# A change to a kernel

A Trainium2 kernel in raw Bass. Each change is traced through the code before it is run; then its result is given, and at the end why.

## The inputs

From the reference program:

~~~python
D_MODEL = 1024
BATCH = 1
SEQ = 512
DEPTH = 2
HEAD_DIM = 64
PLE_DIM = 256
GRID_W = 64
ROPE_THETA = 10000.0
RMS_EPS = 1e-6
D_FF = 2816
A_HEADS = 12
A_KV_HEADS = 4
A_GROUP = A_HEADS // A_KV_HEADS
A_RADIUS = 128
B_PAIRS = ((128, 1), (512, 4), (2048, 16))
B_SLOTS = 4
B_HEADS = B_SLOTS * len(B_PAIRS)
C_HEADS = D_MODEL // HEAD_DIM
NA_KH = 8
NA_KW = 16
A_Q = A_HEADS * HEAD_DIM
A_KV = A_KV_HEADS * HEAD_DIM
B_W = B_HEADS * HEAD_DIM
AB_IN = A_Q + 2 * A_KV + 3 * B_W
AB_OUT = A_Q + B_SLOTS * HEAD_DIM
C_IN = 3 * C_HEADS * HEAD_DIM
C_OUT = C_HEADS * HEAD_DIM
N_EVEN = (DEPTH + 1) // 2
N_ODD = DEPTH // 2
NEG_INF = -1e30
DEPTH_2 = 1
NORM_EPS = 1e-6
RWKV_HEADS = 8
RWKV_HEAD = 64
RWKV_W = RWKV_HEADS * RWKV_HEAD
DECAY_LORA = 64
ICLR_LORA = 64
GATE_LORA = 128
VRES_LORA = 32
RWKV_LN_EPS = 64e-5
N_DIR = 2
RWKV_COLS = 3 * RWKV_W + N_DIR * DECAY_LORA + N_DIR * ICLR_LORA + GATE_LORA
POOL_WINDOWS = (2, 4, 8, 16)
POOL_GROUPS = len(POOL_WINDOWS)
ATT_HEADS = 8
def setup_inputs(seed=0):
    out = dict(first_inputs(seed))
    for name, value in second_inputs(seed + 1).items():
        if name != "x":
            out[name + "_2"] = value
    return out
def setup_inputs(seed=0):
    import zlib
    import numpy as np
    out = dict(_drawn_inputs(seed))
    spreads = {}
    factors = {'norm_mix': 2.787,
     'sink_a': 64.0,
     'norm_ple': 3.532,
     'rwkv_w2_2': 4.778,
     'rwkv_k_k_2': 14.415,
     'rwkv_k_a_2': 2.777,
     'rwkv_ln_w_2': 3.422,
     'rwkv_ln_b_2': 7.748,
     'q_norm_2': 8.0,
     'k_norm_2': 8.0,
     'norm_ffn_2': 3.205}
    for name, (base, spread) in spreads.items():
        noise = np.random.default_rng([zlib.crc32(name.encode()), seed]).standard_normal(out[name].shape)
        drawn = base * np.exp(spread * noise) if base else spread * noise
        out[name] = __import__('jax').numpy.asarray(drawn.astype(out[name].dtype))
    for name, factor in factors.items():
        out[name] = (out[name] * factor).astype(out[name].dtype)
    return out
~~~

## The kernel

This version passes the check below. Parts that the changes do not touch are left out, as marked.

~~~python
import math
from contextlib import ExitStack
import numpy as np
import concourse.bass as bass
from concourse import mybir
F32 = mybir.dt.float32
F32R = mybir.dt.float32r
ALU = mybir.AluOpType
ACT = mybir.ActivationFunctionType
AX_X = mybir.AxisListType.X
P = 128
S = 512
# ... lines 13 to 33 left out
SIGNALS = {kind: sem for sem, kinds in {
    "rwkv_sums": "kk_sum kk_spread low ysum bonus_sum ysq_sum y_spread g_sum",
    "rwkv_curves": "shift_a y_scaled kk_raw kk_sq kk_root lora_wd lora_gd low_sigmoid decay_in decay_ex grow iclr_mix ex_kept in_kept bonus_in ysq ysq_sum_out",
    "rwkv_vectors": "shift_sum shift_own omka kk_max kk_inv kk bt shift_b shifted scan cum_ex cum_in rt kk_iclr al key ktl "
                    "kk_late key_late al_late bt_late ktl_late rt_late bon_first "
                    "bon ysum_out bonus_sum_out y_inv y_normed rwkv_out",
    "rwkv_spare": "raw_edge v_edge ptc bonus_prod y_bonus",
    "chunk_sums": "chunk_sum state_clear",
# ... lines 42 to 51 stand in the diff
    def __init__(self, nc, ctx):
        self.nc, self.ctx = nc, ctx
        self.sems, self.raised, self.value = {}, {}, {}
        self.counting = True
    def sem(self, kind):
        if kind not in self.sems:
            self.sems[kind] = self.ctx.enter_context(self.nc.semaphore(kind))
        return self.sems[kind]
    def up(self, kind, *key, also=(), by=1):
        kind, key = SIGNALS.get(kind, kind), (kind, *key)
        n = self.raised.get(kind, 0) + by
        self.raised[kind] = n
        if self.counting:
            self.value.update({name: (kind, n) for name in (key, *also)})
        assert self.value[key] == (kind, n) or by == 16, key
        return self.sem(kind)
    def at(self, *name):
        if not name or (self.counting and name not in self.value):
            return None, 0
        kind, n = self.value[name]
        return self.sem(kind), n
class Mute:
    def then_inc(self, sem, by=1):
        return self
# ... lines 76 to 83 left out
    def wait_ge(self, sem, n):
        if sem is not None and self.passed.get(id(sem), 0) < n:
            self.passed[id(sem)] = n
            self.e.wait_ge(sem, n)
class Quiet(Lane):
    def wait_ge(self, sem, n):
        pass
# ... lines 91 to 95 left out
        before = self.freed.get(i, ())
# ... lines 97 to 103 left out
    def of(self, *key):
        return self.items[self.place[key]]
# ... lines 106 to 111 left out
def at(w, *ix):
    return each(lambda p: p[:, ix[0], :] if len(ix) == 1 else p[:, ix[0], ix[1], :], w)
# ... lines 114 to 136 left out
    def __init__(self, nc, at, made=None):
        self.nc, self.at, self.made = nc, at, [] if made is None else made
    def buf(self, n, name, dtype=F32):
        self.made.append(name)
        t = self.nc.alloc_sbuf_tensor_at(f"{name}{len(self.made)}", [P, n], dtype, offset=SBUF_AT + 4 * self.at)
        self.at += -(-n // 8) * 8
        return t[:, :]
# ... lines 144 to 154 left out
def plan_memory(k):
    a = Arena(k.nc, 0)
    k.ident, k.ones, k.bones, k.rot1, k.rot2 = (a.buf(P, "const") for _ in range(5))
# ... lines 158 to 213 left out
    work = a.copy()
# ... lines 215 to 239 left out
    m.DT, m.offT, m.Y, m.ZT, m.G, m.V1 = (b.buf(512, n) for n in ("DT_W", "offT", "Y2_Y8", "Y4_ZT", "G", "QtW"))
# ... lines 241 to 247 left out
    k.wide += [far.buf(2 * SLOT, "slot")]
# ... lines 249 to 292 left out
    b.at = early.at + 2176
# ... lines 294 to 305 left out
    a = top.copy()
    m = k.ex = Kernel()
    b = a.copy()
    m.hn_hi, m.hn_lo = (a.buf(4096, n, F32R).rearrange("p (i f) -> p i f", i=4) for n in ("hn_hi", "hn_lo"))
    m.ys = [b.pair("ys", 1024) for _ in range(4)]
    g = a.copy()
# ... lines 312 to 317 stand in the diff
    assert a.at <= z.at
    a = z.copy()
    m.xn_all = a.buf(KT * 512, "xe")
    m.xn = [m.xn_all[:, i * 512:(i + 1) * 512] for i in range(KT)]
    m.router, m.fold, m.iota, m.slotcol = a.buf(256, "router"), a.buf(16, "fold"), a.buf(64, "iota"), a.buf(8, "slotcol")[:, 0:1]
    m.sels = a.buf(1024, "sels")
    m.slotT = a.buf(512, "slotT")
    b = a.copy()
    m.lT, m.work, m.eq, m.ones5 = (a.buf(512, n) for n in ("logitT", "topk", "eq", "onesf"))
    m.onehot = [b.buf(512, "onehot", F32R) for _ in range(4)]
    m.hn_full = a.copy().buf(4096, "hn_full").rearrange("p (i f) -> p i f", i=4)
# ... lines 329 to 331 left out
    once.insert(0, Arena(k.nc, a.at - 4096, a.made).buf(2 * SLOT, "slot"))
# ... lines 333 to 335 left out
    m.hT = [token_area.buf(1024, "hT") for _ in range(2)] + [h_area.buf(1024, "hT") for _ in range(2)]
    m.gain = h_area.buf(1024, "gain")
    assert a.at <= SBUF_END - 4 * SLOT
    k.wide += [far.buf(2 * SLOT, "slot"), m.xn_all] + once
# ... lines 340 to 377 left out
def plan_weights(k):
    k.order, k.first = weight_order(k.ins)
    slots, place, held = [0, 1], {}, {2: ("bonus_prod", 3), 3: ("bonus_prod", 3),
                                      4: ("h", "n10", 7), 5: ("h", "n10", 7), 6: ("turned_xe", 7), 7: ("turned_xe", 7),
# ... lines 382 to 384 left out
    for b, (src, n, split) in enumerate(k.order):
        if b == k.first["g2_pool"]:
            slots = [2, 3] + slots
# ... lines 388 to 393 left out
        if b == k.first["w2_gate"] + 6:
            slots = [2] + slots
        if b == k.first["exp"] + 2:
            slots = [10, 11, 4, 5, 6, 7, 8, 9] + slots
        if b == k.first["exp"] + 6:
            slots = [i for i in slots if i < 8]
# ... lines 400 to 415 left out
def slot(k, b):
# ... lines 417 to 424 left out
def sp_weights(k, upto):
    sp, L = k.sp, k.led
    while k.brought < min(upto, len(k.order)):
        b = k.brought
        src, n, split = k.order[b]
# ... lines 430 to 435 left out
        sp.e.dma_start(dst, src).then_inc(L.up(f"w_in{i}", b, by=16, also=[("w_in", b)]), 16)
        k.brought += 1
def act_weight(k, b):
    if b not in k.part_of:
        return
    act, L = k.act, k.led
    act.wait_ge(*L.at("w_in", b))
    act.wait_ge(*L.at(*k.part_of[b][1]))
    act.e.activation(part(k, b)[0], slot(k, b), ACT.Copy).then_inc(L.up("w_hi", b))
def dve_weight(k, b):
    if b not in k.part_of:
        return
    dve, L = k.dve, k.led
    hi, lo = part(k, b)
    dve.wait_ge(*L.at("w_hi", b))
    dve.e.tensor_tensor(lo, slot(k, b), hi.bitcast(F32), ALU.subtract).then_inc(L.up("w_lo", b))
def pe_norm(k, nm):
    pe, L = k.pe, k.led
    bank, freed = k.banks.take(("norm", nm), ("root", nm))
# ... lines 455 to 458 left out
    pool, L = k.pool, k.led
# ... lines 460 to 464 left out
def act_norm(k, nm, i, gain=None, x=None, free=(), by_column=False):
    act, L = k.act, k.led
# ... lines 467 to 472 left out
    if gain:
        act.wait_ge(*L.at(*free))
        src, dst = (from_rows(k.h[i]), by_cols(x[i][0])) if by_column else (k.h[i], x[i][0])
        act.e.activation(dst, src, ACT.Copy, scale=vec(k, gain, i)).then_inc(L.up("x_hi", nm, i))
def dve_norm(k, nm, i, gain, x, by_column=False):
    dve, L = k.dve, k.led
    dve.wait_ge(*L.at("x_hi", nm, i))
    src, hi, lo = k.h[i], x[i][0].bitcast(F32), x[i][1]
    if by_column:
        src, hi, lo = from_rows(src), by_cols(hi), by_cols(lo)
    dve.e.scalar_tensor_tensor(out=lo, in0=src, scalar=vec(k, gain, i), in1=hi, op0=ALU.mult,
                               op1=ALU.subtract).then_inc(L.up("x_lo", nm, i))
def act_root(k, nm, free=(), by_column=False):
    act, L = k.act, k.led
    act.wait_ge(*L.at("squares_in", nm))
    act.wait_ge(*L.at(*free))
    src, dst = k.banks.of("norm", nm)[:, :], k.rstd
    if by_column:
        src, dst = from_rows(src), by_cols(dst)
    act.e.activation(dst, src, ACT.Sqrt, scale=1.0 / D, bias=k.eps).then_inc(L.up("root", nm))
    k.sq_last = ("squares_in", nm)
def dve_root(k, nm):
    dve, L = k.dve, k.led
    dve.wait_ge(*L.at("root", nm))
    dve.e.reciprocal(k.rstd, k.rstd).then_inc(L.up("rstd", nm))
def pe_idle(k, name, n, ready, weights, moving):
    pe, e, L = k.pe, k.pe.e, k.led
    pe.wait_ge(*L.at(*ready))
    bank, freed = k.banks.take(("idle", name), ("idle", name))
    pe.wait_ge(*L.at(*freed))
    for i in range(n):
        last = e.matmul(bank[:, 0:moving.shape[-1]], weights, moving, start=True, stop=True)
    last.then_inc(L.up("idle", name))
def pe_ffn(k, f, nm, nx):
    pe, e, L = k.pe, k.pe.e, k.led
# ... lines 508 to 519 left out
        up, freed = k.banks.take(("up", f, m), ("up_scaled", f, m))
# ... lines 521 to 529 left out
        bank, freed = k.banks.take(("down", f, m), ("h", nx, m))
# ... lines 531 to 540 left out
def act_ffn(k, f, nm, nx, gain):
    act, e, L = k.act, k.act.e, k.led
    hid, sg, b0, d0 = k.ffn_hid[f], k.ffn_sg, k.first[f"gu{f}"], k.first[f"dn{f}"]
    for m in range(FF):
# ... lines 545 to 552 left out
        e.activation(hid[m][0], g, ACT.Copy).then_inc(L.up("hid_hi", f, m))
# ... lines 554 to 559 left out
    dve, e, L = k.dve, k.dve.e, k.led
# ... lines 561 to 572 left out
        e.tensor_tensor(u, k.banks.of("up", f, m)[:, :], k.rstd, ALU.mult).then_inc(L.up("up_scaled", f, m))
# ... lines 574 to 587 left out
    pe, e, L = k.pe, k.pe.e, k.led
# ... lines 589 to 607 left out
    pe, e, L = k.pe, k.pe.e, k.led
    bank, freed = k.banks.take(("rot", st, m), ("rot_sin", st, m))
# ... lines 610 to 613 left out
    pool, L = k.pool, k.led
# ... lines 615 to 618 left out
    sp, L, m = k.sp, k.led, k.ab
# ... lines 620 to 627 left out
    dve, L, m = k.dve, k.led, k.ab
# ... lines 629 to 637 left out
    pe, e, L = k.pe, k.pe.e, k.led
    bank, freed = k.banks.take(("rT", st, 0), ("rT", st, 0))
# ... lines 640 to 645 left out
        last = e.transpose(bank[:, i * P:(i + 1) * P], part, k.ident)
# ... lines 647 to 649 left out
    bank, freed = k.banks.take(("rT", st, 1), ("rT", st, 1))
    pe.wait_ge(*L.at(*freed))
    for i in range(4):
        last = e.transpose(bank[:, i * P:(i + 1) * P], cls(k.rstd)[:, i, :], k.ident)
    last.then_inc(L.up("rstd_turned", st, 1))
def dve_rstd_turn(k, st, rT):
    dve, L = k.dve, k.led
# ... lines 657 to 660 left out
    pe, e, L = k.pe, k.pe.e, k.led
# ... lines 662 to 664 left out
        bank, freed = k.banks.take(("v", st, g, i), ("v_out", st, g, i))
# ... lines 666 to 672 left out
def act_values(k, st, g, width, dst, rcol, turned=1):
    act, e, L = k.act, k.act.e, k.led
    for i in range(4):
        act.wait_ge(*L.at("v", st, g, i))
        act.wait_ge(*L.at("rT", st, turned))
        e.activation(dst(i), k.banks.of("v", st, g, i)[:, 0:width], ACT.Copy, scale=rcol(i)).then_inc(L.up("v_out", st, g, i))
# ... lines 679 to 681 left out
    pe, e, L = k.pe, k.pe.e, k.led
# ... lines 683 to 732 left out
def act_attention(k, st, m, units):
    act, e, L = k.act, k.act.e, k.led
    n = len(units)
    for t in range(n + 6):
        if 0 <= t - 6 < n:
# ... lines 738 to 741 left out
            e.activation(m.rb[s % 3], k.banks.of("pv", st, s)[:, P:2 * P], ACT.Copy).then_inc(L.up("inv_out", st, s))
        if 0 <= t - 4 < n:
# ... lines 744 to 747 left out
            for g in range(0, nb, 4):
                c = min(4, nb - g) * P
                act.wait_ge(*L.at("turned", st, s, 0, g))
                e.activation(m.pt[s % 2][0][:, g * P:g * P + c], k.banks.of("turn", st, s, 0, g)[:, 0:c],
                             ACT.Copy).then_inc(L.up("probsT_a", st, s, g, also=[("probsT_a", st, s)]))
        if 0 <= t - 2 < n:
# ... lines 754 to 756 left out
            for par in range(2):
                sc = m.sc[s % len(m.sc)][par]
                src = sc[:, 0:w] if u["mask"] else k.banks.of("scores", st, s, par, 0)[:, 0:w]
                if not u["mask"] and s >= len(m.sc):
                    act.wait_ge(*L.at("turned", st, s - len(m.sc), par))
                e.activation(sc[:, 0:w], src, ACT.Exp, bias=stat[:, 4 + par:5 + par], accum_out=stat[:, 6 + par:7 + par]).then_inc(
# ... lines 763 to 767 left out
    pool, L = k.pool, k.led
# ... lines 769 to 775 left out
    dve, e, L = k.dve, k.dve.e, k.led
# ... lines 777 to 860 left out
def act_classes(k):
    act, e, L, m = k.act, k.act.e, k.led, k.ab
    act.wait_ge(*L.at("roped", "ab", 19))
    for j in range(KT):
        e.activation(f4(m.xc[j][0]), cls(k.xa[j][0].bitcast(F32)), ACT.Copy).then_inc(L.up("class_hi", "ab", j))
def pool_classes(k):
    pool, e, L, m = k.pool, k.pool.e, k.led, k.ab
# ... lines 868 to 870 left out
def sp_ab(k):
    sp, e, L = k.sp, k.sp.e, k.led
    m, ins = k.ab, k.ins
    sp.wait_ge(*L.at("down", 0, 7))
    for dst, src in ((m.cos, ins["rope1"][0]), (m.sin, ins["rope1"][1])):
        e.dma_start(dst, src).then_inc(L.up("rope_in", "ab", 0, by=16, also=[("rope_in", "ab", 1)]), 16)
    for dst, src in ((m.ma, ins["mask_a"]), (m.mb1, ins["mask_b1"]), (m.mb23, ins["mask_b23"]),
                     (m.sink, ins["sink_a"].to_broadcast([P, 12]))):
        e.dma_start(dst, src).then_inc(L.up("mask_in", "ab", by=16), 16)
# ... lines 880 to 905 left out
    dve, e, L, m, b = k.dve, k.dve.e, k.led, k.ab, k.first
# ... lines 907 to 936 left out
    pe, e, L = k.pe, k.pe.e, k.led
# ... lines 938 to 941 left out
        bank, freed = k.banks.take(("out", st, m), ("h", nx, m))
# ... lines 943 to 948 left out
    act, L = k.act, k.led
# ... lines 950 to 960 left out
def act_scaled(k, nm, i, gain):
    act, L = k.act, k.led
    act.e.activation(k.ex.xn[i], k.h[i], ACT.Copy, scale=vec(k, gain, i)).then_inc(L.up("h_scaled", nm, i))
def dve_out(k, st, nx, b0, gain, x):
    dve, e, L = k.dve, k.dve.e, k.led
# ... lines 966 to 995 left out
def act_edges(k, nm):
    act, e, L, m = k.act, k.act.e, k.led, k.c
    for j in range(KT):
        act.wait_ge(*L.at("x_lo", nm, j))
        e.activation(m.xe[j][0].rearrange("p (a t) -> p a t", a=2), key_tile(k.xa[j][0].bitcast(F32), 0), ACT.Copy).then_inc(
            L.up("edge_hi", "c", j))
def pool_edges(k, nm):
    pool, e, L, m = k.pool, k.pool.e, k.led, k.c
# ... lines 1004 to 1010 left out
    sp, e, L = k.sp, k.sp.e, k.led
# ... lines 1012 to 1041 left out
    dve, e, L, m, b = k.dve, k.dve.e, k.led, k.c, k.first
# ... lines 1043 to 1058 left out
    sp, e, L = k.sp, k.sp.e, k.led
# ... lines 1060 to 1063 left out
    pe, e, L, m = k.pe, k.pe.e, k.led, k.ple
# ... lines 1065 to 1083 left out
    act, e, L, m = k.act, k.act.e, k.led, k.ple
# ... lines 1085 to 1103 left out
    dve, e, L, m = k.dve, k.dve.e, k.led, k.ple
# ... lines 1105 to 1132 left out
    pe, L, m = k.pe, k.led, k.ple
    for z, (nm, acc) in enumerate((("n8", k.sqsum), ("n9", m.sqsum))):
        bank, freed = k.banks.take(("norm", nm), ("root", "n8") if z == 0 else ("root_sum",))
# ... lines 1136 to 1139 left out
    pool, L, m = k.pool, k.led, k.ple
# ... lines 1141 to 1147 left out
    act, e, L, m = k.act, k.act.e, k.led, k.ple
# ... lines 1149 to 1157 left out
    dve, L = k.dve, k.led
# ... lines 1159 to 1163 left out
    act, e, L = k.act, k.act.e, k.led
# ... lines 1165 to 1169 left out
    dve, e, L = k.dve, k.dve.e, k.led
# ... lines 1171 to 1180 left out
    e, L = k.pool.e, k.led
# ... lines 1182 to 1186 left out
    pe, e, L, m = k.pe, k.pe.e, k.led, k.ex
# ... lines 1188 to 1194 left out
        last = k.pe.e.matmul(bank[:, 0:4], tok(sq, i), token_pick(k, i), start=start and i == 0, stop=stop and i == 3)
# ... lines 1196 to 1204 left out
    sp, L = k.sp, k.led
# ... lines 1206 to 1211 left out
    sp, L = k.sp, k.led
# ... lines 1213 to 1215 left out
    pe, e, L, m = k.pe, k.pe.e, k.led, k.rw
# ... lines 1217 to 1229 left out
        bank, freed = k.banks.take(("proj", "rw", i), ("proj_out", "rw", i))
# ... lines 1231 to 1259 left out
    pe, e, L = k.pe, k.pe.e, k.led
# ... lines 1261 to 1263 left out
    bank, freed = k.banks.take(("proj", "ax", i), ("qk_sq", i))
# ... lines 1265 to 1267 left out
        last = three(e, bank[:, :], at(w, i % 2, j), k.xs[j], j, KT)
    last.then_inc(L.up("proj", "ax", i, also=[("w_used", b)] if i % 2 or i == 4 else []))
def pe_pool_proj(k, i):
    pe, e, L = k.pe, k.pe.e, k.led
# ... lines 1272 to 1274 left out
    bank, freed = k.banks.take(("proj", "pl", i), ("proj_out", "pl", i))
    pe.wait_ge(*L.at(*freed))
    for j in range(KT):
        last = three(e, bank[:, :], at(w, i % 2, j), k.xs[j], j, KT)
    last.then_inc(L.up("proj", "pl", i, also=[("w_used", b)] if i % 2 else []))
def pe_post(k):
    pe, e, L, m, x = k.pe, k.pe.e, k.led, k.rw, k.ax
    def bank_for(key, freed, held=False):
        bank, before = k.banks.take(key, freed, held)
        pe.wait_ge(*L.at(*before))
        return bank
# ... lines 1286 to 1290 left out
        bank = bank_for((name, i), freed)
# ... lines 1292 to 1298 left out
        bank = bank_for(("ysum", j), ("ysum_out", j))
# ... lines 1300 to 1307 left out
    bank = bank_for(("ysq_sum",), ("ysq_sum_out",))
# ... lines 1309 to 1332 left out
        bank = bank_for(("g_sum", j), ("rwkv_out", j))
        e.matmul(bank[:, :], tok(gw, j), m.lora[2], start=True, stop=True).then_inc(L.up("g_sum", j))
    bank = bank_for(("rT", "ax"), ("rT", "ax"))
    for i in range(4):
        last = e.transpose(bank[:, i * P:(i + 1) * P], tok(k.rstd, i), k.ident)
# ... lines 1338 to 1346 left out
    act, e, L, m = k.act, k.act.e, k.led, k.rw
# ... lines 1348 to 1351 left out
        e.activation(col(m.KK, j), col(m.K, j), ACT.Copy, scale=vec(k, "k_k", j)).then_inc(L.up("kk_raw", j))
# ... lines 1353 to 1425 left out
    act, e, L, x = k.act, k.act.e, k.led, k.ax
# ... lines 1427 to 1433 left out
    act, e, L, m, x, b = k.act, k.act.e, k.led, k.rw, k.ax, k.first
# ... lines 1435 to 1461 left out
    dve, e, L, m = k.dve, k.dve.e, k.led, k.rw
# ... lines 1463 to 1471 left out
    dve, e, L, m = k.dve, k.dve.e, k.led, k.rw
# ... lines 1473 to 1589 left out
    dve, e, L, x = k.dve, k.dve.e, k.led, k.ax
# ... lines 1591 to 1599 left out
def dve_pool_in(k, i):
    dve, e, L, m = k.dve, k.dve.e, k.led, k.pl
# ... lines 1602 to 1609 left out
    src, n = z, 528
    for s in range(i + 1):
# ... lines 1612 to 1616 left out
        e.tensor_tensor(dst[:, 0:n], src[:, 0:n], src[:, st:st + n], ALU.add).then_inc(L.up("z_sum", i, s))
        src = dst
# ... lines 1619 to 1621 left out
    e.tensor_tensor(m.pooled[i], src[:, x0:x0 + 512], m.icnt[:, i * 512:(i + 1) * 512], ALU.mult).then_inc(L.up("z_mean", i))
# ... lines 1623 to 1625 left out
    dve, e, L, m, x, b = k.dve, k.dve.e, k.led, k.rw, k.ax, k.first
# ... lines 1627 to 1670 left out
    pool, e, L, m = k.pool, k.pool.e, k.led, k.rw
# ... lines 1672 to 1685 left out
    pool, e, L, m, x, p = k.pool, k.pool.e, k.led, k.rw, k.ax, k.pl
# ... lines 1687 to 1727 left out
def pe_scan(k):
    pe, e, L, m = k.pe, k.pe.e, k.led, k.rw
    A, C, V, S = "chunk_copy", "chunk_sum", "chunk_vector", "chunk_product"
    def bank_for(name, i, b, freed):
        bank, before = k.banks.take((name, i, b), freed)
        pe.wait_ge(*L.at(*before))
        return bank
    def product(name, i, freed, lhs, rhs, n=64):
        bank = bank_for(name, i, 0, freed)
# ... lines 1737 to 1745 left out
    for t, i, s in chunk_turns():
# ... lines 1747 to 1749 left out
        Y2, Y4, Y8, ZT, G = own(m.Y), own(m.ZT), own(m.Y), own(m.ZT), own(m.G)
# ... lines 1751 to 1868 left out
def act_scan(k):
    act, e, L, m = k.act, k.act.e, k.led, k.rw
    A, S = "chunk_copy", "chunk_product"
    def whole(name, i, dst):
        act.wait_ge(*L.at(S, name, i))
        e.activation(dst, k.banks.of(name, i, 0)[:, :], ACT.Copy).then_inc(L.up(A, name, i))
    for t, i, s in chunk_turns():
# ... lines 1876 to 1881 left out
        if s == 2:
            whole("Y4", i, m.ZT)
            act.wait_ge(*L.at(S, "Q2", i))
            for b in (1, 0):
                if b == 0:
                    act.wait_ge(*L.at("chunk_vector", "Q2", i, 0))
                e.activation(X[:, b * 256:(b + 1) * 256].rearrange("p (h t) -> p h t", h=4),
                             k.banks.of("Q2", i, b).rearrange("p (h t) -> p h t", h=4)[:, :, 64:128], ACT.Copy).then_inc(
# ... lines 1890 to 1894 left out
        if s == 6:
            for d in range(2):
                h = HALVES[1 - d]
                act.wait_ge(*L.at(S, "vT", i, d))
                e.activation(m.UV[d][h, :], k.banks.of("vT", i, d)[h, :], ACT.Copy).then_inc(L.up(A, "vT", i, d))
            for d in range(2) if i < 7 else ():
                act.wait_ge(*L.at(S, "bkT", i, d))
                e.activation(m.bkT[d], k.banks.of("bkT", i, d)[:, :], ACT.Copy).then_inc(L.up(A, "bkT", i, d))
        if s == 7:
            whole("MV", i, m.MV)
        if s == 8 and i < 4:
            act.wait_ge(*L.at(S, "y1", i))
            act.wait_ge(*L.at("al_late"))
            for d in range(2):
                c = chunk_at(d, i) * 64
                e.activation(f4(k.y_rwkv)[:, :, c:c + 64], f4(k.banks.of("y1", i, 0)[:, d * 256:(d + 1) * 256]), ACT.Copy).then_inc(
# ... lines 1911 to 1913 left out
        if s == 10:
            act.wait_ge(*L.at(S, "U", i))
            for d in range(2):
                h = HALVES[d]
                e.activation(m.UV[d][h, :], k.banks.of("U", i, 0)[h, :], ACT.Copy).then_inc(L.up(A, "U", i, d))
# ... lines 1919 to 1921 left out
        if i == 7 and 1 <= s < 9:
            act.wait_ge(*L.at(S, "NT", 7))
            e.activation(k.xs[s - 1][0], k.h[s - 1], ACT.Copy, scale=k.gains[:, s - 1:s]).then_inc(L.up("x_hi", "xs", s - 1))
# ... lines 1925 to 1931 left out
        if i == 0 and 2 <= s < 6:
            j = s - 2
            act.wait_ge(*L.at("bonus_prod", j))
            e.activation(m.bo[j], m.bo[j], ACT.Copy, scale=vec(k, "r_k", j)).then_inc(L.up("bonus_in", j))
def pool_scan(k):
    pool, e, L, m = k.pool, k.pool.e, k.led, k.rw
# ... lines 1938 to 1959 left out
def dve_scan(k):
# ... lines 1961 to 1970 left out
    for t, i, s in chunk_turns():
# ... lines 1972 to 2008 left out
        if s == 5:
            dve.wait_ge(*L.at(S, "Z", i))
            e.tensor_tensor(heads8(m.G), heads8(k.banks.of("Z", i, 0)), mask(6, 8), ALU.add).then_inc(L.up(V, "G1", i))
# ... lines 2012 to 2026 left out
        for name, at_s, n in (("G2", 6, 32), ("G3", 7, 16)):
            if s == at_s:
                dve.wait_ge(*L.at(S, name, i))
                for d in range(2):
                    new = k.banks.of(name, i, 0)[HALVES[d], 0:8 * n].rearrange("p (h t) -> p h t", h=8)
                    one = m.masks[HALVES[d], 384 + (64 - n if d == 0 else 0):448 - (0 if d == 0 else 64 - n)]
                    e.tensor_tensor(late(m.G, d, n), new, one.unsqueeze(1).to_broadcast([64, 8, n]), ALU.add).then_inc(
# ... lines 2034 to 2094 left out
def act_pool_mix(k):
    act, e, L, m = k.act, k.act.e, k.led, k.pl
    for i in range(4):
        act.wait_ge(*L.at("pool_mixed", i))
        e.activation(k.y_pool[i][0], m.pooled[i], ACT.Copy).then_inc(L.up("ypool_hi", i))
# ... lines 2100 to 2117 left out
def sp_ax(k):
    sp, L, m = k.sp, k.led, k.ax
    sp.wait_ge(*L.at("bonus_prod", 3))
    for dst, src in ((m.cos, k.ins["rope2"][0]), (m.sin, k.ins["rope2"][1])):
        sp.e.dma_start(dst, src).then_inc(L.up("rope_in", by=16), 16)
# ... lines 2123 to 2150 left out
def act_merge(k, nx):
    act, e, L, m = k.act, k.act.e, k.led, k.mg
    act.wait_ge(*L.at("att_out", "ax", 15))
    for j in range(4):
        e.activation(m.yr[j][0], col(k.y_rwkv, j), ACT.Copy).then_inc(L.up("yr_hi", j))
    for i in range(KT):
# ... lines 2157 to 2163 left out
        if i == 3:
            act.wait_ge(*L.at("merged", 0))
            e.activation(m.out[0][0], m.mg[0], ACT.Copy).then_inc(L.up("mg_hi", 0))
    act.wait_ge(*L.at("gate2", 7, 2))
    for i in range(1, KT):
        act.wait_ge(*L.at("merged", i))
        e.activation(m.out[i][0], m.mg[i], ACT.Copy).then_inc(L.up("mg_hi", i))
# ... lines 2171 to 2209 left out
def sp_experts(k):
    sp, L, m = k.sp, k.led, k.ex
    sp.wait_ge(*L.at("branch", 7, 2))
    for dst, src in ((m.router, k.ins["router"]), (m.fold, k.ins["fold"]), (m.iota, k.ins["iota"]), (m.slotcol, k.ins["slotcol"]),
                     (m.sels, k.ins["sels"])):
        sp.e.dma_start(dst, src).then_inc(L.up("router_in", by=16), 16)
def pool_experts(k):
    pool, e, L, m = k.pool, k.pool.e, k.led, k.ex
    pool.wait_ge(*L.at("h", "n10", 7))
    e.memset(m.affT, 0.0).then_inc(L.up("zeros", 0))
    e.memset(m.slotT, 0.0).then_inc(L.up("zeros", 1))
    e.memset(m.ones5, 1.0).then_inc(L.up("zeros", 2))
    for i in range(4):
        for half in range(2):
            c = slice(half * 512, (half + 1) * 512)
            pool.wait_ge(*L.at("hn_full", i, half))
            e.tensor_tensor(m.hn_lo[:, i, c], m.hn_full[:, i, c], m.hn_hi[:, i, c].bitcast(F32), ALU.subtract).then_inc(
# ... lines 2227 to 2230 left out
def pe_product(k, name, i, lhs, ready, between=None, held=False):
# ... lines 2232 to 2238 left out
    for j in range(4):
        pe.wait_ge(*L.at("w_in", b0 + j))
        for kk in range(2):
            t = 2 * j + kk
            pe.wait_ge(*L.at(*ready(t)))
            for c in range(2):
                for a in range(2):
                    w = slot(k, b0 + j)[:, a * SLOT + kk * 1024 + c * 512:a * SLOT + kk * 1024 + c * 512 + 512]
# ... lines 2247 to 2252 left out
def pe_last_blocks(k, banks, blocks, lhs):
    pe, e, L = k.pe, k.pe.e, k.led
    for j in blocks:
        c, b = j // 2, k.first["exp_down7"] + j
        pe.wait_ge(*L.at("w_in", b))
        for kk in range(4):
            t = 4 * (j % 2) + kk
            for a in range(2):
                w = slot(k, b)[:, a * SLOT + kk * 512:a * SLOT + kk * 512 + 512]
                last = e.matmul(banks[c][a * 64:a * 64 + 64, :], lhs(t, a), w, start=(t == 0), stop=(t == 7))
        last.then_inc(L.up("exp_down", 7, j, also=[("w_used", b)]))
def pool_last(k):
    pool, e, L, m = k.pool, k.pool.e, k.led, k.ex
    pool.wait_ge(*L.at("gain_in"))
    for i, half in TOKEN_HALVES[0:4]:
        c = slice(half * 512, (half + 1) * 512)
        pool.wait_ge(*L.at("out_square", i))
        e.tensor_tensor(m.hT[i][:, c], m.hT[i][:, c], m.gain[:, c], ALU.mult).then_inc(L.up("out_gained", i, half))
def pe_experts(k, nm, nx):
    pe, e, L, m = k.pe, k.pe.e, k.led, k.ex
    def bank_for(name, freed):
        bank, before = k.banks.take(name, freed)
        pe.wait_ge(*L.at(*before))
        return bank
    bank_for(("router",), ("logits_in",))
    for j in range(4):
        pe_router(k, nm, j)
    sums = bank_for(("token_sums",), ("token_root",))
# ... lines 2281 to 2284 left out
    last.then_inc(L.up("router_sum"))
    pe.wait_ge(*L.at("squared", nm, 7))
    pe_token_sums(k, sums, k.sq[1], False, True).then_inc(L.up("token_sum"))
    def turn_h(i):
        for half in range(2):
            bank = bank_for(("h", i, half), ("hT", i, half))
            for j in range(4):
                last = e.transpose(tok(bank[:, :], j), tok(k.h[4 * half + j], i), k.ident)
            last.then_inc(L.up("turned_h", 2 * i + half))
    def turn_tokens(i):
        for half in range(2):
            bank = bank_for(("xe", i, half), ("hn_full", i, half))
            for j in range(4):
                last = e.transpose(tok(bank[:, :], j), tok(m.xn[4 * half + j], i), k.ident)
            last.then_inc(L.up("turned_xe", 2 * i + half))
    bank = bank_for(("logits",), ("logits_scaled",))
    pe.wait_ge(*L.at("logits_in"))
    for i in range(4):
        last = e.matmul(bank[:, i * 16:(i + 1) * 16], tok(m.lT, i), m.fold, start=True, stop=True)
    last.then_inc(L.up("logits_turned"))
    turn_tokens(0)
    turn_tokens(1)
    bank = bank_for(("affT",), ("affT",))
    pe.wait_ge(*L.at("aff"))
    aff = m.small[:, 0:64].rearrange("p (i e) -> p i e", i=4)
    for i in range(4):
        last = e.transpose(bank[0:16, i * P:(i + 1) * P], aff[:, i, :], k.ident)
    last.then_inc(L.up("aff_turned"))
    turn_tokens(2)
    turn_tokens(3)
    pe.wait_ge(*L.at("topk", 2))
    turn_h(0)
    turn_h(1)
    pe.wait_ge(*L.at("topk", 5))
# ... lines 2319 to 2328 stand in the diff
    pe_idle(k, "turned", 2, ("slot",), k.ident, k.ident)
    def dispatch(q, b):
        bank = bank_for(("dispatch", q, b), ("xg", q, b))
        for z in range(2):
            t, out = 2 * b + z, bank[:, z * 256:(z + 1) * 256]
            for i in range(4):
                pe.wait_ge(*L.at("G", q, i))
                pe.wait_ge(*L.at("hn_lo", i, 1))
                G = m.G[:, q // 2, i, q % 2 * 256:q % 2 * 256 + 256]
                e.matmul(out, m.hn_hi[:, i, t * P:(t + 1) * P], G, start=(i == 0), stop=False)
                last = e.matmul(out, m.hn_lo[:, i, t * P:(t + 1) * P], G, start=False, stop=(i == 3))
        last.then_inc(L.up("dispatched", q, b))
    def spread(i):
        bank = bank_for(("spread", i), ("onehot", i))
        pe.wait_ge(*L.at("slotT"))
        e.matmul(bank[:, :], tok(m.sels, i), m.slotT, start=True, stop=True).then_inc(L.up("spread", i))
        bank = bank_for(("gv", i), ("vals", i))
        pe.wait_ge(*L.at("affT"))
        e.matmul(bank[:, :], tok(m.sels, i), m.affT, start=True, stop=True).then_inc(L.up("gv_sum", i))
    def combine(z, t):
        i, half = TOKEN_HALVES[t]
        bank = bank_for(("combine", z, t), ("h_add", z, t))
# ... lines 2351 to 2356 left out
    def down(i):
        hT = m.hidT[i % 2]
        pe.wait_ge(*L.at("hidT_b", i))
        pe_product(k, "exp_down", i, lambda t, a: hT[:, t * P + a * 64:t * P + a * 64 + 64], lambda t: ("hidT_a", i))
# ... lines 2361 to 2368 left out
    for i in range(8):
# ... lines 2370 to 2385 left out
        for c in range(2):
            bank = bank_for(("hidT", i, c), ("hidT_b" if c else "hidT_a", i))
            pe.wait_ge(*L.at("hid_e", i, c))
            for j in range(4):
                last = e.transpose(tok(bank[:, :], j), m.hid[:, c * 512 + j * P:c * 512 + (j + 1) * P], k.ident)
# ... lines 2391 to 2394 left out
    hT = m.hidT[1]
    lhs = lambda t, a: hT[:, t * P + a * 64:t * P + a * 64 + 64]
    banks = [bank_for(("exp_down", 7, c), ("exp_down_out", 7, c)) for c in range(2)]
    pe.wait_ge(*L.at("hidT_a", 7))
    pe.wait_ge(*L.at("hidT_b", 7))
# ... lines 2400 to 2405 left out
def act_experts(k, nm, nx):
    act, e, L, m = k.act, k.act.e, k.led, k.ex
    aff = m.small[:, 0:64].rearrange("p (i e) -> p i e", i=4)
    act.wait_ge(*L.at("token_sum"))
    e.activation(m.rT[:, 0:4], k.banks.of("token_sums")[:, 0:4], ACT.Sqrt, scale=1.0 / D, bias=k.eps).then_inc(L.up("token_root"))
    act_table(k, "exp", ACT.Exp)
    act.wait_ge(*L.at("logits"))
    e.activation(aff, aff, ACT.Exp).then_inc(L.up("aff_exp"))
    act.wait_ge(*L.at("token_rstd"))
    for i in range(4):
        for half in range(2):
            c = slice(half * 512, (half + 1) * 512)
            act.wait_ge(*L.at("turned_xe", 2 * i + half))
# ... lines 2419 to 2425 stand in the diff
    def xg(q, b):
        act.wait_ge(*L.at("dispatched", q, b))
        e.activation(m.xg[:, q // 2, 2 * b:2 * b + 2, q % 2 * 256:q % 2 * 256 + 256],
                     k.banks.of("dispatch", q, b).rearrange("p (z s) -> p z s", z=2), ACT.Copy).then_inc(
            L.up("xg_a", q, b, also=[("xg", q, b)]))
    def down(i, halves=range(2)):
# ... lines 2432 to 2436 left out
        for c in halves:
            if i == 7:
                act.wait_ge(*L.at("exp_down", 7, 2 * c + 1))
            e.activation(m.ys_of(i)[0][:, c * 512:(c + 1) * 512], k.banks.of("exp_down", i, c)[:, :], ACT.Copy,
                         scale=m.vals[:, i:i + 1]).then_inc(L.up("ys_hi", i, c))
    xg(0, 1)
    xg(0, 3)
    for i in range(8):
        if i in QUARTERS:
            xg(QUARTERS[i], 1)
        for c in range(2):
# ... lines 2448 to 2450 left out
            e.activation(m.hid[:, c * 512:(c + 1) * 512], k.banks.of("exp_gate", i, c)[:, :], ACT.Silu).then_inc(
                L.up("silu_e", i, c, also=[("exp_gate_out", i, c)]))
# ... lines 2453 to 2459 left out
        e.activation(m.hidT[i % 2][:, 512:1024], k.banks.of("hidT", i, 1)[:, :], ACT.Copy).then_inc(L.up("hidT_b", i))
    act_table(k, "last_root", ACT.Sqrt)
    def square(t):
        i, half = TOKEN_HALVES[t]
        act.wait_ge(*L.at("h_add", 4, t))
        if t >= 2:
            act.wait_ge(*L.at("out_square", t - 2))
        e.activation(m.sq[t % 2], m.hT[i][:, half * 512:(half + 1) * 512], ACT.Square, accum_out=m.ss[:, 2 * i + half:2 * i + half + 1]).then_inc(
            L.up("out_square", t))
    def root(i):
        act.wait_ge(*L.at("out_total", i))
        e.activation(m.out_r[:, i:i + 1], m.total[:, i:i + 1], ACT.Sqrt, scale=1.0 / D, bias=k.eps).then_inc(L.up("out_root", i))
# ... lines 2472 to 2483 left out
    for i in range(4):
        act.wait_ge(*L.at("out_gained", i, 0))
        act.wait_ge(*L.at("out_inv", i))
        y = m.hT[i][:, 0:512]
        e.activation(y, y, ACT.Copy, scale=m.out_r[:, i:i + 1]).then_inc(L.up("out_low", i, 0, also=[("normed", i, 0)]))
def dve_experts(k, nm, nx):
    dve, e, L, m = k.dve, k.dve.e, k.led, k.ex
    aff = m.small[:, 0:64].rearrange("p (i e) -> p i e", i=4)
    slot_of = m.small[:, 64:128].rearrange("p (i e) -> p i e", i=4)
    m4, s4 = m.small[:, 128:132], m.small[:, 132:136]
    dve.wait_ge(*L.at("router_sum"))
    e.tensor_copy(m.lT, k.banks.of("router")[:, :]).then_inc(L.up("logits_in"))
    dve.wait_ge(*L.at("token_root"))
    e.reciprocal(m.rT[:, 0:4], m.rT[:, 0:4]).then_inc(L.up("token_rstd"))
    dve.wait_ge(*L.at("logits_turned"))
    dve.wait_ge(*L.at("token_rstd"))
    l3 = k.banks.of("logits")[:, 0:64].rearrange("p (i e) -> p i e", i=4)
    e.tensor_tensor(aff, l3, m.rT[:, 0:4].unsqueeze(2).to_broadcast([P, 4, 16]), ALU.mult).then_inc(L.up("logits_scaled"))
    dve.wait_ge(*L.at("logits_scaled"))
    e.tensor_reduce(m4, aff, AX_X, ALU.max).then_inc(L.up("logit_max"))
    dve.wait_ge(*L.at("logit_max"))
    e.tensor_tensor(aff, aff, m4.unsqueeze(2).to_broadcast([P, 4, 16]), ALU.subtract).then_inc(L.up("logits"))
    dve.wait_ge(*L.at("aff_exp"))
    e.tensor_reduce(s4, aff, AX_X, ALU.add).then_inc(L.up("aff_sum"))
    dve.wait_ge(*L.at("aff_sum"))
    e.reciprocal(s4, s4).then_inc(L.up("aff_inv"))
    dve.wait_ge(*L.at("aff_inv"))
# ... lines 2511 to 2520 stand in the diff
        dve.wait_ge(*L.at("top_eight", z))
        e.match_replace(m.work[0:16], m.mx8[0:16], src[0:16], -1.0).then_inc(L.up("topk", z))
    dve.wait_ge(*L.at("topk", 7))
# ... lines 2524 to 2533 stand in the diff
        if q >= 2:
            dve.wait_ge(*L.at("exp_gate", 0))
        for i in range(4):
            e.tensor_tensor(m.G[:, q // 2, i, q % 2 * 256:q % 2 * 256 + 256].rearrange("p (a s) -> p a s", a=4),
                            m.iota.unsqueeze(1).to_broadcast([P, 4, 64]),
                            slot_of[:, i, q * 4:q * 4 + 4].unsqueeze(2).to_broadcast([P, 4, 64]), ALU.is_equal).then_inc(
# ... lines 2540 to 2545 stand in the diff
                      k.banks.of("dispatch", q, b).rearrange("p (z s) -> p z s", z=2)).then_inc(
            L.up("xg_d", q, b, also=[("xg", q, b)]))
    def spread(i):
        dve.wait_ge(*L.at("spread", i))
        if i >= 4:
            dve.wait_ge(*L.at("combine", i // 2 - 2, 7))
# ... lines 2552 to 2556 left out
    def combine(z, t):
        i, half = TOKEN_HALVES[t]
        y = m.hT[i][:, half * 512:(half + 1) * 512]
        dve.wait_ge(*L.at("combine", z, t))
        dve.wait_ge(*(L.at("h_add", z - 1, t) if z else L.at("hT", i, half)))
        e.tensor_tensor(y, k.banks.of("combine", z, t)[:, :], y, ALU.add).then_inc(L.up("h_add", z, t))
    def down(i, halves=range(2)):
        for c in halves:
            dve.wait_ge(*L.at("ys_hi", i, c))
# ... lines 2566 to 2570 left out
    for i in range(8):
# ... lines 2572 to 2578 left out
        for c in range(2):
            dve.wait_ge(*L.at("exp_up", i))
            dve.wait_ge(*L.at("silu_e", i, c))
# ... lines 2582 to 2604 left out
    def total(i):
        dve.wait_ge(*L.at("out_square", 4 + i))
        e.tensor_tensor(m.total[:, i:i + 1], m.ss[:, 2 * i:2 * i + 1], m.ss[:, 2 * i + 1:2 * i + 2], ALU.add).then_inc(L.up("out_total", i))
    def inverse(i):
        dve.wait_ge(*L.at("out_root", i))
# ... lines 2610 to 2632 left out
def sp_start(k):
    sp, e, L, c = k.sp, k.sp.e, k.led, k.ins["consts"]
    e.dma_start(k.vecs, k.ins["vecs"]).then_inc(L.up("vecs_in", by=16), 16)
    src = k.order[0][0]
    def first_half(z):
        e.dma_start(slot(k, 0)[:, z * 1024:(z + 1) * 1024], src[:, z * 1024:(z + 1) * 1024]).then_inc(L.up(f"first_in{z}", by=16), 16)
# ... lines 2639 to 2644 left out
    for dst, src in ((k.ones, c[1]), (k.ident, c[0]), (k.bones, c[2]), (k.rot1, c[3]), (k.rot2, c[4])):
        e.dma_start(dst, src).then_inc(L.up("const_in", by=16), 16)
def act_first(k):
# ... lines 2648 to 2652 left out
    for z in range(2):
        for i in range(1, KT) if z else (0,):
            act.wait_ge(*L.at("h", "n0", i))
            e.activation(k.xa[i][0], k.h[i], ACT.Copy, scale=vec(k, "norm_ffn1_0", i)).then_inc(L.up("x_hi", "n0", i))
        act.wait_ge(*L.at(f"first_in{z}"))
        e.activation(hi[:, z * 1024:(z + 1) * 1024], slot(k, 0)[:, z * 1024:(z + 1) * 1024], ACT.Copy).then_inc(L.up("first_hi", z))
# ... lines 2659 to 2662 left out
def dve_first(k):
# ... lines 2664 to 2668 left out
    for z in range(2):
# ... lines 2670 to 2673 left out
        e.tensor_tensor(lo[:, c], slot(k, 0)[:, c], hi[:, c].bitcast(F32), ALU.subtract).then_inc(
            L.up("w_lo", ("first", z), also=[("w_lo", 0)] if z else []))
    dve_weight(k, 1)
def sp_program(k):
# ... lines 2678 to 2706 left out
    k.sp.wait_ge(*k.led.at("hT", 3, 1))
    k.sp.e.dma_start(k.ex.gain, k.ins["gain"]).then_inc(k.led.up("gain_in", by=16), 16)
    sp_weights(k, 10 ** 6)
    for i in range(4):
        for half in (1, 0):
            c = slice(half * 512, (half + 1) * 512)
            k.sp.wait_ge(*k.led.at("normed", i, half))
            k.sp.e.dma_start(k.out[i][:, c], k.ex.hT[i][:, c]).then_inc(k.led.up("stored", by=16), 16)
# ... lines 2715 to 2969 left out
~~~

## The check

Each version is built for the chip and then run in the instruction-level simulator with its race detector on. The run must end, and the outputs must be finite and agree with the reference within bounds. A version can fail by a data race, a semaphore race, a deadlock, NaN or inf, wrong values, a read of memory that it has not written, or a refusal by the build. The simulator fills memory that was never written with NaN and refuses most reads of bytes that still belong to an earlier tile.

## Change 1, to the kernel above

~~~diff
--- before.py
+++ after.py
@@ -42,10 +42,10 @@
     "chunk_copies": "chunk_copy y_copied",
     "chunk_vectors": "chunk_vector state_sum state y_more y_added",
     "pool_vectors": "z_in z_sum z_mean pooled pool_mixed ypool_lo",
-    "router_sums": "router_sum token_sum turned_h logits_turned aff_turned turned_xe slot_turned",
-    "router_vectors": "logits_in token_rstd logits_scaled logit_max logits aff_sum aff_inv aff affT top_eight topk chosen slot_scan slotT slot G",
+    "router_sums": "router_sum token_sum turned_h logits_turned aff_turned turned_xe chosen_turned slot_turned",
+    "router_vectors": "logits_in token_rstd logits_scaled logit_max logits aff_sum aff_inv aff top_eight topk chosen slot_scan slotT slot G",
     "expert_sums": "dispatched gv_sum spread combine hid_turned exp_gate exp_up exp_down",
-    "expert_curves": "token_root hT out_square out_root aff_exp hn_hi hn_full xg_a ys_hi silu_e hidT_b",
+    "expert_curves": "token_root hT out_square out_root aff_exp affT chosen_out hn_hi hn_full xg_a ys_hi silu_e hidT_b",
     "expert_vectors": "out_total out_inv xg_d onehot vals h_add ys_lo hid_e hidT_a",
 }.items() for kind in kinds.split()}
 class Ledger:
@@ -312,6 +312,7 @@
     m.G = a.buf(4096, "G", F32R).rearrange("p (h i s) -> p h i s", h=2, i=4)
     once = [Arena(k.nc, a.at - 2048, a.made).buf(2 * SLOT, "slot")]
     m.hid, m.hidT = a.buf(1024, "hide"), [a.buf(1024, "hidT") for _ in range(2)]
+    m.picked = a.buf(64, "picked")
     m.small, m.rT, m.vals, m.mx8 = a.buf(4 * 16 * 4 + 16, "small"), a.buf(8, "rT"), a.buf(8, "vals"), a.buf(8, "mxe")
     m.ss, m.total, m.out_r = m.small[:, 144:152], m.small[:, 152:156], m.small[:, 156:160]
     m.affT = a.buf(512, "affT")
@@ -2319,10 +2320,13 @@
     turn_h(2)
     turn_h(3)
     pe_idle(k, "chosen", 3, ("topk", 7), k.ident, k.ident)
-    pe_idle(k, "scanned", 4, ("chosen",), k.ident, k.ident)
-    pe_idle(k, "slots", 3, ("slot_scan",), k.ident, k.ident)
+    bank = bank_for(("chosen",), ("chosen_out",))
+    pe.wait_ge(*L.at("chosen"))
+    for i in range(4):
+        last = e.transpose(bank[:, i * 16:(i + 1) * 16], m.eq[0:16, i * P:(i + 1) * P], k.ident[0:16, 0:16])
+    last.then_inc(L.up("chosen_turned"))
     bank = bank_for(("slot",), ("slot",))
-    pe.wait_ge(*L.at("slotT"))
+    pe.wait_ge(*L.at("slot_scan"))
     for i in range(4):
         last = e.transpose(bank[:, i * 16:(i + 1) * 16], m.slotT[0:16, i * P:(i + 1) * P], k.ident[0:16, 0:16])
     last.then_inc(L.up("slot_turned"))
@@ -2419,7 +2423,13 @@
             bank = k.banks.of("xe", i, half)[:, :]
             e.activation(m.hn_hi[:, i, c], bank, ACT.Copy, scale=m.rT[:, i:i + 1]).then_inc(L.up("hn_hi", i, half))
             e.activation(m.hn_full[:, i, c], bank, ACT.Copy, scale=m.rT[:, i:i + 1]).then_inc(L.up("hn_full", i, half))
+    act.wait_ge(*L.at("topk", 0))
+    act.wait_ge(*L.at("zeros", 0))
+    e.activation(m.affT[0:16], k.banks.of("affT")[0:16, :], ACT.Copy).then_inc(L.up("affT"))
     for i in range(4):
+        if i == 2:
+            act.wait_ge(*L.at("chosen_turned"))
+            e.activation(m.picked, k.banks.of("chosen")[:, 0:64], ACT.Copy).then_inc(L.up("chosen_out"))
         for half in range(2):
             act.wait_ge(*L.at("turned_h", 2 * i + half if i < 2 else 7))
             e.activation(m.hT[i][:, half * 512:(half + 1) * 512], k.banks.of("h", i, half)[:, :], ACT.Copy).then_inc(L.up("hT", i, half))
@@ -2511,10 +2521,8 @@
     e.tensor_tensor(aff, aff, s4.unsqueeze(2).to_broadcast([P, 4, 16]), ALU.mult).then_inc(L.up("aff"))
     dve.wait_ge(*L.at("aff_turned"))
     dve.wait_ge(*L.at("zeros", 2))
-    e.tensor_copy(m.affT[0:16], k.banks.of("affT")[0:16, :]).then_inc(L.up("affT"))
-    dve.wait_ge(*L.at("affT"))
     for z in range(8):
-        src = m.work if z else m.affT
+        src = m.work if z else k.banks.of("affT")
         if z:
             dve.wait_ge(*L.at("topk", z - 1))
         e.max(m.mx8[0:16], src[0:16]).then_inc(L.up("top_eight", z))
@@ -2524,10 +2532,9 @@
     e.tensor_scalar(m.eq[0:16], m.work[0:16], 0.0, None, ALU.is_lt).then_inc(L.up("chosen"))
     dve.wait_ge(*L.at("chosen"))
     e.tensor_tensor_scan(m.slotT[0:16], m.ones5[0:16], m.eq[0:16], 0.0, ALU.mult, ALU.add).then_inc(L.up("slot_scan"))
-    dve.wait_ge(*L.at("slot_scan"))
-    e.tensor_tensor(m.slotT[0:16], m.slotT[0:16], m.eq[0:16], ALU.mult).then_inc(L.up("slotT"))
     dve.wait_ge(*L.at("slot_turned"))
-    e.tensor_copy(m.small[:, 64:128], k.banks.of("slot")[:, 0:64]).then_inc(L.up("slot"))
+    dve.wait_ge(*L.at("chosen_out"))
+    e.tensor_tensor(m.small[:, 64:128], k.banks.of("slot")[:, 0:64], m.picked, ALU.mult).then_inc(L.up("slot"))
     dve.wait_ge(*L.at("slot"))
     dve.wait_ge(*L.at("router_in"))
     def one_hot(q):
@@ -2540,6 +2547,7 @@
                 L.up("G", q, i))
     one_hot(0)
     one_hot(1)
+    e.tensor_tensor(m.slotT[0:16], m.slotT[0:16], m.eq[0:16], ALU.mult).then_inc(L.up("slotT"))
     def xg(q, b):
         dve.wait_ge(*L.at("dispatched", q, b))
         e.tensor_copy(m.xg[:, q // 2, 2 * b:2 * b + 2, q % 2 * 256:q % 2 * 256 + 256],
~~~

### Trace

1. The hunks in diff order.
   - Names: `chosen_turned` joins `router_sums`. `affT` leaves `router_vectors` for `expert_curves`, and `chosen_out` joins `expert_curves`.
   - Plan: `m.picked`, 64 words, goes between `hidT` and `small`. `small`, `rT`, `vals`, `mx8` and `affT` move up 64 words.
   - PE: two idle blocks go. Four transposes of `m.eq` into a new bank `chosen` arrive. The slot transposes wait on `slot_scan` instead of `slotT`.
   - ACT: the `affT` copy out of PSUM comes after the token copies. A copy of bank `chosen` to `picked` comes before the `hT` copies of i = 2.
   - DVE top-k: the `affT` copy and its wait go, and pass z = 0 reads the PSUM bank.
   - DVE slots: the early mask multiply goes, and `slot` becomes PSUM times `picked`.
   - DVE tail: the in-place mask of `slotT` runs after `one_hot(1)`.

2. Semaphores. Can one name now be raised by two engines? `expert_curves` holds `token_root hT out_square out_root aff_exp affT chosen_out hn_hi ...`, and the printed raises of these are ACT instructions. `affT` is now raised by `e.activation(m.affT[0:16], ...)`, and `chosen_out` by an activation. `router_sums` gains a PE transpose. `slotT` stays in `router_vectors` and is still raised on DVE, after eight `G` raises. `L.up` counts in emission order and `at` looks a name up in `self.value`, so the move gives `slotT` a larger count, not a stale one. Each semaphore still has one raising engine.

3. Space. `picked` adds 256 bytes per partition before `assert a.at <= z.at`. The construction of `z` is left out, so the total cannot be formed. The `once` slot starts at `a.at - 2048` just after `G` and has 4096 words: the last 2048 words of `G`, then `hid` (1024) and `hidT[0]` (1024). It ends before `hidT[1]`, so it reaches neither `picked` nor the moved buffers. The next plan restarts from `z.copy()`, so the insertion does not move it in the printed lines.

4. Pass z = 0 on DVE. `src = ... k.banks.of("affT")`; `e.max(m.mx8[0:16], src[0:16])`. Who writes these bytes? Four transposes fill `bank[0:16, i*128:(i+1)*128]`, i = 0..3, all 512 columns, then raise `aff_turned`, on which DVE waits. `match_replace` reads the same bank and writes `m.work[0:16]`. Is PSUM legal here? The Trainium skill's PSUM page lets VectorE read any dtype and take at most one tensor input from PSUM, and it excepts the value-load and replace pair. `mx8` is SBUF in any case. The output is SBUF. The operand is legal, and pass z = 1 reads `work` after waiting `topk` 0, the middle pass z = 4 after `topk` 3, and z = 7 after `topk` 6.

5. Do ACT and DVE meet in that bank? ACT has `act.wait_ge(*L.at("topk", 0))` before its read. `topk` 0 is raised by `match_replace`, the last DVE read of the bank, and the max before it was waited through `top_eight` 0. The reads are separated. ACT also waits `zeros` 0, which orders its write of 16 rows after the pool memset of `affT`. Rows 16 to 127 stay zero for the PE's `gv` products, which still wait on `affT`.

6. Who reuses the bank? Its take names `("affT",)` as the freeing event, now the ACT copy. The allocator is partly left out. With eight banks in rotation, the order router, token_sums, logits, xe(0,0) to xe(1,1), affT gives affT bank 7, and the takes xe(2,0) to xe(3,1), h(0,0), h(0,1), h(1,0), h(1,1) bring h(1,1) to bank 7. The PE then waits for ACT's `affT`. ACT reaches it after all `turned_xe`, which the PE issued earlier, and after `topk` 0, which needs only `aff_turned`. ACT's first `hT` copy comes later and is not needed for this. There is no cycle.

7. The new wait at ACT's i = 2. ACT copies hT(0,0) to hT(1,1) on `turned_h` 0 to 3, then waits `chosen_turned`. Can the PE reach those transposes? It first issues turn_h(2) and turn_h(3). In rotation these take banks 0 to 3, freed by `hn_full`, which is past. Then idle `chosen` takes h(0,0)'s bank, `chosen` takes h(0,1)'s and `slot` takes h(1,0)'s, all freed by hT copies before the new wait. Idle `turned` takes h(1,1)'s. Does a smaller rotation of six banks close a cycle? `chosen` would take h(1,1)'s, still before the wait. `slot` would take h(2,0)'s, which ACT frees after `chosen_out`, and `chosen_out` does not need `slot`. No cycle appears there either.

8. DVE side of that chain. `topk` 2, 5 and 7 and `chosen` need no later ACT work. After `slot_scan` DVE waits `slot_turned` and `chosen_out`. The PE issues the chosen transposes before the slot transposes and waits only `slot_scan` for the latter. ACT needs `chosen_turned` and `turned_h` 3. All can be met.

9. The transposes of `m.eq`. `m.eq[0:16, i*128:...]` with `k.ident[0:16, 0:16]` gives `[128, 16]` at columns 16i, the shapes of the slot transposes. `eq` is written in full on rows 0:16 by the `is_lt`, and the PE waits `chosen`. Nothing accumulates, so bits cleared within the bank do no harm. `picked` gets 64 written columns, and bank `chosen` is freed by `chosen_out`.

10. The arithmetic. The scan computes `state * 1 + eq`, a running count up to 64. Formerly it was masked and then transposed. Now the transpose of the count is multiplied by the transpose of the mask: the same product, element for element, in column order i*16 + e. The multiply reads one PSUM and one SBUF input and writes `small[:, 64:128]`. `one_hot` waits `slot`.

11. The late in-place mask. Scan, then no DVE wait on `slot_scan`: is its result read stale? The Trainium skill's VectorE page warns that a same-engine read after write is not made safe by program order. DVE has waited `slot_turned`, whose transposes waited `slot_scan`, so scan completion is implied. The same wait puts the PE's reads of unmasked `slotT` before the overwrite. PE `spread` waits `slotT`, thus sees masked values.

12. Overlay. `m.onehot` lies over `lT`, `work`, `eq`, `ones5`. Could a one-hot write destroy `eq` before the late mask reads it? DVE's `spread(i)` waits `("spread", i)`, and that product waits `slotT`, raised by the mask. Closed. The mask sits before every `xg` on DVE, and the `G` writes for q = 0 and 1 need nothing from the PE beyond `slot_turned`, so a PE `spread` placed before a dispatch would also be met.

13. Removed items. `dve.wait_ge(*L.at("affT"))` protected DVE's read of SBUF `affT`, a read that is gone. The removed idle blocks raised names under `idle` that no printed line waits on. ACT's `picked` write has one reader, DVE, after `chosen_out`.

14. Weighing. No fault was met. The riskiest access is the DVE read of bank `affT` beside the ACT copy and the PE's reuse, closed by `act.wait_ge(*L.at("topk", 0))` and the freeing key `("affT",)`. Next is the late `slotT` mask, closed by `dve.wait_ge(*L.at("slot_turned"))`. What remains open is the unprinted room before `z` and the allocator's lines. The forecast is that the version passes.

Verdict before the run: it passes the check (chance of passing: 86 in 100).

### Result

The version passed the check. It also gave the right result on a Trainium2 chip.

## Why change 1 passed

A near version failed with a data race:

~~~text
PsumBankConflict: PSUM bank conflict (core 0): Activation READ(bank1) and the earlier DVE READ(bank1) both use PSUM bank 1, partitions 0-31, and nothing orders them: the earlier instruction is DVE instruction #2051 and engine Activation is only synchronized with DVE instructions through #2049.
Prior Instruction I-25705 : DVE MatchReplace wait:S[router_vectors]>=9 out=[dt.float32@topk469_517_set:[[512, 16], [1, 512]]] in=[dt.float32@mxe459_507_set:[[8, 16], [1, 8]], dt.float32@bank1_set:[[512, 16], [1, 512]]] imm_value=-1.0  update:S[router_vectors]++1
[cut]
~~~

From that version to this one:

~~~diff
--- before.py
+++ after.py
@@ -2306,5 +2306,5 @@
     turn_tokens(0)
     turn_tokens(1)
-    bank = bank_for(("affT",), ("topk", 0))
+    bank = bank_for(("affT",), ("affT",))
     pe.wait_ge(*L.at("aff"))
     aff = m.small[:, 0:64].rearrange("p (i e) -> p i e", i=4)
@@ -2424,4 +2424,5 @@
             e.activation(m.hn_hi[:, i, c], bank, ACT.Copy, scale=m.rT[:, i:i + 1]).then_inc(L.up("hn_hi", i, half))
             e.activation(m.hn_full[:, i, c], bank, ACT.Copy, scale=m.rT[:, i:i + 1]).then_inc(L.up("hn_full", i, half))
+    act.wait_ge(*L.at("topk", 0))
     act.wait_ge(*L.at("zeros", 0))
     e.activation(m.affT[0:16], k.banks.of("affT")[0:16, :], ACT.Copy).then_inc(L.up("affT"))
~~~

The easiest place to break was PSUM bank `affT`. DVE now reads it directly in pass z = 0 (`src = m.work if z else k.banks.of("affT")`), while ACT copies the same 16 rows into `m.affT`. Both accesses are reads, but the Trainium skill's PSUM page says that two engines in one bank and quadrant collide, reads against reads included. `act.wait_ge(*L.at("topk", 0))` orders them, because `topk` 0 is raised by the `match_replace` that reads the bank last.

The near version lacks this wait. It also frees the bank on `topk` 0 instead of `affT`, but that key governs only the PE's reuse of the bank, not the order of ACT against DVE. Its message names an Activation READ and the earlier DVE MatchReplace READ of bank 1, partitions 0-31. The printed `S[router_vectors]>=9` is `top_eight` 0: eight raises from `logits_in` to `aff` precede it, so `topk` 0 is the tenth. Activation was ordered only through DVE #2049, and the MatchReplace is #2051. The ACT instruction is not printed; it is likely the `affT` copy.

The mask moved past the transpose holds as well. `slot_turned` implies a finished scan, and `small` receives the transposed count times the transposed mask, the same product as before.

The trace in hindsight. The forecast was right, by the right cause. Step 5 decided it: it found both readers and the ordering wait, and the near version's run confirms that hazard.

Step 8 is false in "waits only `slot_scan` for the latter": `bank_for(("slot",), ("slot",))` also waits for the bank's previous user to free it. Step 7 had covered that wait, so the conclusion stands. Step 6 is false in "needs only `aff_turned`": DVE also waits `zeros` 2 before the first pass, a pool memset that waits only `h` of `n10`, so no cycle arises. Step 13 is false in saying that no printed line waits on the `idle` names: `pe_idle` gives each as its bank's freeing key, and the next taker of that bank waits on it. The removed blocks took their bank takes with them, so no wait is left without its raise.

Steps 6 and 7 rested on a guessed rotation, since the allocator is left out. Their "bank 7" is counted from an assumed start, whereas the near run prints bank 1; the recounted orders for eight and six banks agree with the text. Step 3 left the room before `z` open. The pass settles that room and the feared slot and bank cycles.

To carry over. When a copy out of PSUM moves to another engine while the old engine begins to read the bank directly, check that the second reader waits on the first reader's last access to that bank, although both only read.
